# A change to a kernel

A Trainium2 kernel in raw Bass. Each change is traced through the code before it is run; then its result is given, and at the end why.

## The inputs

From the reference program:

~~~python
D_MODEL = 1024
BATCH = 1
SEQ = 512
DEPTH = 1
CTX_LEN = 256
GRID_W = 64
N_MIXERS = 2
EPS = 1e-6
N_MOD = 6
HG_EXPAND = 128
HG_HEADS = D_MODEL // HG_EXPAND
HG_DV = D_MODEL // HG_HEADS
HG_CHUNK = 64
N_HG_PROJ = 5
POOL_WINDOWS = (2, 4, 8, 16)
POOL_GROUPS = len(POOL_WINDOWS)
POOL_GDIM = D_MODEL // POOL_GROUPS
N_EXPERTS = 16
N_EXPERT_GROUPS = 4
EXPERTS_PER_GROUP = N_EXPERTS // N_EXPERT_GROUPS
TOP_K = 2
D_EXPERT = 256
DEPTH_2 = 2
CHUNK = 64
N_CONV_LAYERS = (DEPTH_2 + 1) // 2
N_GDN_LAYERS = DEPTH_2 // 2
CONV_WIDTH = 3
GDN_HEADS = 8
GDN_HEAD_DIM = D_MODEL // GDN_HEADS
GDN_QK_DIM = GDN_HEADS * GDN_HEAD_DIM
GDN_V_DIM = GDN_HEADS * GDN_HEAD_DIM
GDN_CONV_WIDTH = 4
GDN_IN_DIM = 2 * GDN_QK_DIM + 2 * GDN_V_DIM + 2 * GDN_HEADS
N_GROUPS = 8
EXPERTS_PER_GROUP_2 = 8
N_EXPERTS_2 = N_GROUPS * EXPERTS_PER_GROUP_2
D_EXPERT_2 = D_MODEL // 4
D_SHARED = D_MODEL // 2
MOE_BLOCK = 128
NORM_EPS = 1e-6
_drawn_inputs = setup_inputs
def setup_inputs(seed=0):
    out = dict(first_inputs(seed))
    for name, value in second_inputs(seed + 1).items():
        if name != "x":
            out[name + "_2"] = value
    return out
def setup_inputs(seed=0):
    import zlib
    import numpy as np
    out = dict(_drawn_inputs(seed))
    spreads = {}
    factors = {'ctx': 27.267,
     'c_ctx': 6.793,
     'hg_lb_bwd': 2.975,
     'gdn_norm_w_2': 14.11,
     'moe_group_b_2': 5.052,
     'moe_expert_b_2': 5.57,
     'hg_lb_fwd': 4.157}
    for name, (base, spread) in spreads.items():
        noise = np.random.default_rng([zlib.crc32(name.encode()), seed]).standard_normal(out[name].shape)
        drawn = base * np.exp(spread * noise) if base else spread * noise
        out[name] = __import__('jax').numpy.asarray(drawn.astype(out[name].dtype))
    for name, factor in factors.items():
        out[name] = (out[name] * factor).astype(out[name].dtype)
    return out
~~~

## The kernel

This version passes the check below. Parts that the changes do not touch are left out, as marked.

~~~python
F = 1024
# ... lines 2 to 8 stand in the diff
    f32 = mybir.dt.float32
    i32 = mybir.dt.int32
# ... lines 11 to 16 stand in the diff
        return ctx.enter_context(nc.sbuf_tensor(name, shape, dt))
    def sem(name):
        return ctx.enter_context(nc.semaphore(name))
    class Queue:
        def __init__(self, name, chained):
            self.sem, self.n, self.ops, self.chained, self.first = sem(name), 0, [], chained, []
            self.outer = None
        def put(self, fn, waits=(), mark=True):
            waits = list(waits) + self.first
            self.first = []
# ... lines 27 to 33 stand in the diff
                self.n += 1
                self.ops[-1][2] = (self.sem, 1)
            return (self.sem, self.n)
        def begin(self):
            self.last()
            self.outer, self.ops, self.before = self.ops, [], self.n
# ... lines 40 to 46 stand in the diff
    SPQ = Queue("s_sp", False)
    QS = (SPQ, PEQ, VEQ, GPQ, ACQ)
    class Dma:
        def __init__(self, name, queue, n, once=False):
            self.q, self.sems, self.n, self.once = queue, [sem(f"{name}{i}") for i in range(n)], 0, once
        def put(self, fn, waits=()):
            s = self.sems[self.n % len(self.sems)]
            turn = self.n // len(self.sems)
            self.n += 1
            waits = list(waits) + ([(s, 16 * turn)] if turn else [])
            if self.q.chained and self.q.n:
# ... lines 58 to 64 stand in the diff
            return [(s, 16 * ((self.n - i + k - 1) // k)) for i, s in enumerate(self.sems) if self.n > i]
# ... lines 66 to 72 stand in the diff
    def A(fn, *w):
        return ACQ.put(fn, w)
    def G(fn, *w):
        return GPQ.put(fn, w)
    def mm(o, l, r, st, sp, *w):
        PEQ.put(lambda e: e.matmul(o, l, r, start=st, stop=sp), w, mark=None)
    def tr(o, i, *w):
        PEQ.put(lambda e: e.transpose(o, i, ident[:, :]), w, mark=None)
    def act(o, i, f, *w, **kw):
        return A(lambda e: e.activation(o, i, f, **kw), *w)
    def tables():
        ACQ.put(lambda e: e.preload_act_table_set("natural_log_exp_and_others"), mark=False)
    def tt(Q, o, a, b, op, *w):
        return Q(lambda e: e.tensor_tensor(o, a, b, op), *w)
    def ts(Q, o, a, s1, s2, op0, op1, *w):
        if s2 is None:
            return Q(lambda e: e.tensor_scalar(o, a, s1, None, op0), *w)
        return Q(lambda e: e.tensor_scalar(o, a, s1, s2, op0, op1), *w)
    def stt(o, a, s, b, op0, op1, *w):
        return V(lambda e: e.scalar_tensor_tensor(o, a, s, b, op0, op1), *w)
    def red(o, a, op, *w):
        return V(lambda e: e.tensor_reduce(o, a, AX, op), *w)
    def cp(Q, o, a, *w):
        return Q(lambda e: e.tensor_copy(o, a), *w)
# ... lines 97 to 102 left out
    ar = sb("arena", [128, 32256])
    ident, ones, triS, b64 = (sb(n, [128, 128]) for n in ("ident", "ones", "triS", "b64"))
    mf = sb("mf", [128, 128])
    mfi, mbi = sb("mfi", [128, 128], i32), sb("mbi", [128, 128], i32)
    mbc, mbsc, idc = (sb(n, [128, 64]) for n in ("mbc", "mbsc", "idc"))
# ... lines 108 to 114 stand in the diff
    sc = sb("sc", [128, 24])
    mod1 = sb("mod1", [128, 96])
    mod2 = sb("mod2", [128, 96])
    nrm = sb("nrm", [128, 64])
# ... lines 119 to 131 left out
    def bc(a, *shape):
        return a.to_broadcast([a.shape[0], *shape])
    class Bank:
        def __init__(self, i):
            self.i, self.ap, self.free = i, PS[:, i, :], (VEQ.sem, 0)
# ... lines 137 to 140 left out
        def get(self):
            self.n += 1
            return self.which[(self.n - 1) % len(self.which)]
    allb = Banks(banks)
    EXTRA = {8: 14336, 9: 29768}
    class Unit:
        done = None
    class Ring:
        def __init__(self, slots, held):
            self.slots, self.n, self.held = slots, 0, held
        def load(self, src, k, reg=None):
            s = self.slots[self.n % len(self.slots)]
            self.n += 1
            u = Unit()
            u.ap = (ring[:, s * 2048:(s + 1) * 2048] if s < RINGN else view(EXTRA[s], 2048)).rearrange("p (k n) -> p k n", k=k)
            before = self.held.get(s)
            self.held[s] = u
            waits = [lambda: before.done] if before else []
            dst = u.ap
            u.ready = RD.put(lambda e: e.dma_start(dst, src(e) if callable(src) else src), waits)
            return u
        def cols(self, w, c0):
            return self.load(w[:, c0:c0 + 256].rearrange("(k p) n -> p k n", p=128), 8)
    R = Ring(list(range(RINGN)), {})
# ... lines 165 to 196 left out
    ioti = view(0, 128).bitcast(i32)
    G(lambda e: e.iota(ioti, pattern=[[1, 128]], base=0, channel_multiplier=0))
# ... lines 199 to 206 stand in the diff
    z0 = V(lambda e: e.memset(stage, 0.0))
    rows = lambda v: v.rearrange("(r p) -> r p", p=128)
    loads = []
# ... lines 210 to 228 left out
    b0.free = act(cols[:, :], b0.ap, ACT.Copy, PEQ.last())
# ... lines 230 to 236 left out
    at = 0
    vl = []
    for name, src in (("gnorm", I["hg_gnorm"][0]), ("gdn_norm", I["gdn_norm_w_2"][0]), ("rb", I["router_b"]),
                      ("gb0", I["moe_group_b_2"][0]), ("eb0", I["moe_expert_b_2"][0]),
                      ("gb1", I["moe_group_b_2"][1]), ("eb1", I["moe_expert_b_2"][1]),
                      ("alog", I["gdn_a_log_2"][0]), ("dt", I["gdn_dt_bias_2"][0])):
        n = src.shape[0]
        ROWV[name] = vec[:, at:at + n]
# ... lines 245 to 253 stand in the diff
        b = turn.get()
        for r_ in range(2):
            for j in range(4):
                mm(b.ap[32 * j:32 * j + 32, 0:256], crep[which][:, 4 * r_ + j, :], un.ap[:, 4 * r_ + j, :],
                   r_ == 0, r_ == 1, un.ready, crep_done, b.free)
        un.done = PEQ.last()
# ... lines 260 to 265 stand in the diff
        mread[i] = pk = PEQ.last()
        t3 = mtmp[:, 0:2 * nv].rearrange("p (f v) -> p f v", v=nv)
        b.free = red(t3, b.ap[:, 0:256].rearrange("p (f j v) -> p f v j", j=4, v=32)[:, :, 0:nv, :], ALU.add, pk)
# ... lines 269 to 280 stand in the diff
        return cp(V, dst[:, 8:16], mod[:, 8 * ch:8 * ch + 8])
    ab(ABS1[:, 0:16], colA[:, N1:N1 + 8], m1[:, :, 1], 0)
    ab1 = ab(ABS1[:, 16:32], colA[:, N1:N1 + 8], m1[:, :, 0], 0)
    def rstd_of(dst, tiles, n, scratch, *w):
# ... lines 285 to 289 left out
        return act(s, s, ACT.Exp, scale=-0.5)
# ... lines 291 to 296 left out
    for k in range(8):
        b, b2 = allb.get(), allb.get()
# ... lines 299 to 302 left out
        pk = PEQ.last()
        b.free = ts(V, hT[:, k, 0:256], b.ap[:, 0:256], ABS1[:, k:k + 1], ABS1[:, 8 + k:9 + k], ALU.mult, ALU.add, pk)
        b2.free = act(hT[:, k, 256:768], b2.ap, ACT.Identity, pk, ab1, scale=ABS1[:, 16 + k:17 + k], bias=ABS1[:, 24 + k:25 + k])
# ... lines 306 to 310 left out
    act(lt, lt, ACT.Exp, scale=-1.0)
    j = act(lt, lt, ACT.Ln, bias=ones[:, 0:1])
    ts(V, la, nd, 0.0, None, ALU.max, None)
    tt(V, la, la, lt, ALU.add, j)
    tt(V, lbm, la, nd, ALU.subtract)
# ... lines 316 to 321 stand in the diff
    og = view(16384, 4, F)
    for u in range(4):
        un = R.cols(w_in, F + 256 * u)
        for p in range(3):
            b = allb.get()
            for t in (2 * p, 2 * p + 1):
                for k in range(8):
                    mm(b.ap[:, (t % 2) * 256:(t % 2) * 256 + 256], hT[:, k, t * 128:(t + 1) * 128], un.ap[:, k, :],
                       k == 0, k == 7, un.ready, b.free)
            pk = PEQ.last()
            b.free = cp(V, v[:, 2 * p:2 * p + 2, 256 * u:256 * u + 256], b.ap.rearrange("p (t n) -> p t n", t=2), pk)
        un.done = pk
# ... lines 334 to 343 stand in the diff
        qt_.append(view(o, 512))
        kt_.append(view(o + 512, 512))
        kd.append(view(o + 1024, 768))
# ... lines 347 to 352 left out
    T = [view(P0 + 7168 + 768 * i, 768) for i in range(6)]
# ... lines 354 to 359 left out
    M_ = {}
# ... lines 361 to 375 left out
        un.done = PEQ.last()
# ... lines 377 to 385 left out
    def elem(it):
# ... lines 387 to 414 left out
        end = c5[:, :, 63:64] if d == 0 else c5[:, :, 0:1]
        x0 = tt(V, ch(T[0][:, 0:512]), c5[:, 4:12, :], bc(ref, 8, 64), ALU.subtract, j)
        x4 = tt(G, ch(T[4]), bc(end, 12, 64), c5, ALU.subtract, cum)
        e1 = act(T[1][:, 0:512], T[0][:, 0:512], ACT.Exp, x0)
# ... lines 419 to 431 left out
    def body(it):
# ... lines 433 to 436 left out
        made = (M_["ve", it], M_["ge", it])
# ... lines 438 to 441 left out
        pk = PEQ.last()
# ... lines 443 to 451 left out
        ba.free = k1 = cp(V, kz[64:128, 0:4, 1, :], a4[64:128])
        act(kz[0:64, 4:6, 0, :], b4[0:64], ACT.Copy, pk)
        bb.free = k2 = act(kz[64:128, 4:6, 1, :], b4[64:128], ACT.Copy)
        m, o, src = (mfi, mbi)[d], scT[d], bs.ap.rearrange("p (t c) -> p t c", c=128)
        bs.free = sco = V(lambda e, o=o, m=m, src=src: e.copy_predicated(o, bc(m[:, :].unsqueeze(1), 4, 128), src), ps_)
# ... lines 457 to 459 left out
        for s0 in (0, 4, 8):
# ... lines 461 to 465 left out
            for x_, n in enumerate(part):
                s_ = s0 + x_
                kv = b.ap[:, x_ * 128:(x_ + 1) * 128]
                if s_ < 3:
                    dst = Stm[:, s_ % 2, :]
                else:
                    dst = Sall[:, s_ - 3 if d == 0 else 10 - s_, :]
# ... lines 473 to 488 left out
        b3 = b.ap.rearrange("p (t c) -> p t c", c=128)
# ... lines 490 to 495 left out
    def ada_units(n):
        for _ in range(n):
            i, u = ada.pop(0)
            if i < 0:
# ... lines 500 to 505 stand in the diff
            pass
        if it == 0:
            for _ in elem(0):
                pass
    for it in range(16):
# ... lines 511 to 522 left out
        step(E)
        step(B)
# ... lines 525 to 530 stand in the diff
            b = allb.get()
            for t in (2 * p, 2 * p + 1):
                for k in range(8):
                    mm(b.ap[:, (t % 2) * 256:(t % 2) * 256 + 256], hT[:, k, 256 + t * 128:256 + (t + 1) * 128],
                       un.ap[:, k, :], k == 0, k == 7, un.ready, b.free)
            pk = PEQ.last()
            o = sg[:, 2 * p:2 * p + 2, 256 * u:256 * u + 256]
            b.free = act(o, b.ap.rearrange("p (t n) -> p t n", t=2), ACT.Silu, pk, M_["pe", 15])
        un.done = pk
    for t in range(4):
        o = sg[:, t, :].rearrange("p (h d) -> p h d", d=128)
        tt(G, o, o, bc(ROWV["gnorm"].unsqueeze(1), 8, 128), ALU.mult, ACQ.last())
# ... lines 543 to 549 stand in the diff
    jx = LD.put(lambda e: e.dma_start(x, I["x"][0].rearrange("(t p) d -> p t d", p=128)), barrier())
    for t in range(4):
# ... lines 552 to 560 left out
        last = []
# ... lines 562 to 584 left out
    def out_proj(aT, w, kt, evac, *waits):
        for u in range(4):
            un = R.cols(w, 256 * u) if kt == 8 else None
            for p in range(2):
                b = allb.get()
                for t in (2 * p, 2 * p + 1):
                    for k in range(8):
                        mm(b.ap[:, (t % 2) * 256:(t % 2) * 256 + 256], aT[:, k, t * 128:(t + 1) * 128], un.ap[:, k, :],
                           k == 0, k == 7, un.ready, b.free, *waits)
# ... lines 594 to 601 left out
    def add_gated(u, p, b, pk):
        o = tmpo[:, cnt[0] % 2]
        cnt[0] += 1
        fr = tt(V, o, b, bc(grow[:, 256 * u:256 * u + 256].unsqueeze(1), 2, 256), ALU.mult, pk, gr)
        xs = x[:, 2 * p:2 * p + 2, 256 * u:256 * u + 256]
        tt(V, xs, xs, o, ALU.add, jx)
# ... lines 608 to 613 stand in the diff
    XG = [view(16384 + 1024 * i, F) for i in range(3)]
    XGT = [view(19456 + 1024 * i, 8, 128) for i in range(2)]
    SG = [view(21504 + 256 * i, 256) for i in range(2)]
    AA = [view(22016 + 256 * i, 256) for i in range(2)]
    AT = [view(22528 + 256 * i, 2, 128) for i in range(2)]
    YB = [view(23040 + 1024 * i, F) for i in range(2)]
    GROW, DIAG = view(25088, F), view(26112, F)
    SHA = view(27136, 4, 512)
    WR = view(29184, 8, 73)
    RTX = view(29768, 2048)
# ... lines 624 to 632 stand in the diff
            n = 1
            for s in shape:
                n *= s
            o = view(rt[0], *shape)
            rt[0] += n
            assert rt[0] <= 14336
            return o if dt is None else o.bitcast(dt)
# ... lines 640 to 647 left out
        zx = [G(lambda e, o=o: e.memset(o, 0.0)) for o in XG][-1]
# ... lines 649 to 657 left out
        pk = PEQ.last()
        L = tmp(4, NR)
        b3 = b.ap[:, 0:4 * NR].rearrange("p (t n) -> p t n", n=NR)
# ... lines 661 to 726 left out
        for t in range(5):
            o = b.ap[:, t * NE:(t + 1) * NE]
            for s in range(min(t, 3) + 1):
                mm(o, triS[:, :] if s == t else ones[:, :], M[:, s, :], s == 0, s == min(t, 3), j, b.free)
# ... lines 731 to 738 stand in the diff
        pp, ee, oo, bb, ff, hh = (tmp(4, 2) for _ in range(6))
        pos3 = b.ap[:, 0:4 * NE].rearrange("p (t n) -> p t n", n=NE)
        for n, oh in enumerate((oh1, oh2)):
            tt(V, cand, oh, pos3, ALU.mult)
            red(pp[:, :, n], cand, ALU.add)
            tt(V, cand, oh, bc(iota[:, 0:NE].unsqueeze(1), 4, NE), ALU.mult)
            red(ee[:, :, n], cand, ALU.add)
            tt(V, cand, oh, bc(ovs.unsqueeze(1), 4, NE), ALU.mult)
# ... lines 747 to 754 stand in the diff
        stt(oo, bb, float(NE - 1), oo, ALU.add, ALU.add)
# ... lines 756 to 761 stand in the diff
            V(lambda e: e.tensor_single_scalar(hi, hi, 1, ALU.bitwise_and))
            cp(V, ff, hi)
# ... lines 764 to 771 stand in the diff
        tt(V, ob3, bc(iota[:, 0:NB].unsqueeze(1), 8, NB), bc(f8(ee).unsqueeze(2), 8, NB), ALU.is_equal)
        o4 = RTX[:, 0:8 * NB].rearrange("p (t n) -> p t n", t=4)
        tt(V, o4, o4, bc(tok1[:, :].unsqueeze(2), 4, 2 * NB), ALU.mult)
# ... lines 775 to 778 left out
        pk = PEQ.last()
        tk, tz = tmp(NB), tmp(NB)
        idx = tmp(NB, dt=i32)
        cp(V, tk, b.ap[:, 0:NB], pk)
        b.free = VEQ.last()
# ... lines 784 to 787 left out
        big = RTX[:, 0:NOV * NE].rearrange("p (j e) -> p j e", e=NE)
# ... lines 789 to 796 left out
        def shared_steps():
# ... lines 798 to 823 left out
            for t in range(4):
                for n in range(2):
                    b = allb.get()
                    for k in range(4):
                        un = dn[k // 2]
                        mm(b.ap, SHA[:, k, t * 128:(t + 1) * 128], un.ap[:, k % 2, n * 512:(n + 1) * 512],
                           k == 0, k == 3, un.ready, b.free, sh)
                    pk = PEQ.last()
# ... lines 832 to 851 stand in the diff
                ba.free = ts(V, XGT[i][:, k, :], ba.ap[:, k * 128:(k + 1) * 128], ab[:, k:k + 1], ab[:, 8 + k:9 + k],
                             ALU.mult, ALU.add, pk, free["xgt"][i])
            for k in range(4, 8):
                bb.free = act(XGT[i][:, k, :], bb.ap[:, (k - 4) * 128:(k - 3) * 128], ACT.Identity, pk, free["xgt"][i],
                              scale=ab[:, k:k + 1], bias=ab[:, 8 + k:9 + k])
            st[n] = (ba.free, bb.free)
        regs, count = {}, {}
        def unit_srcs(n):
            out_ = []
            for u in range(G_ * n, G_ * n + G_):
                if u < NE:
                    srcs = [w[u].rearrange("(k p) n -> p k n", p=128) for w in (wg, wu, wd)]
                else:
                    jj = u - NE
                    def dyn(w, key, jj=jj):
                        def src(e):
                            if key == 0:
                                regs[jj] = e.value_load(eii[0:1, jj:jj + 1], min_val=0, max_val=NE - 1)
                            return w[bass.ds(regs[jj], 1)].rearrange("a (k p) n -> p (a k) n", p=128)
                        return src
                    srcs = [dyn(wg, 0), dyn(wu, 1), dyn(wd, 2)]
# ... lines 873 to 938 stand in the diff
        for q in QS:
            q.put(fetch, [ei_done], mark=False)
        for j in range(NV):
# ... lines 942 to 958 stand in the diff
            else:
                j = stt(XN[:, t, :], ybuf[2 * t], w12[:, t, 0:1], XN[:, t, :], ALU.mult, ALU.add, gm[2 * t])
            j = stt(XN[:, t, :], ybuf[2 * t + 1], w12[:, t, 1:2], XN[:, t, :], ALU.mult, ALU.add, gm[2 * t + 1])
# ... lines 962 to 974 left out
    def post_norm(y, grow, gr, *w):
        r = rstd_of(rs, [y[:, t, :] for t in range(4)], F, DIAG, *w)
        for t in range(4):
            stt(y[:, t, :], y[:, t, :], rs[:, t:t + 1], grow, ALU.mult, ALU.mult, r, gr)
# ... lines 979 to 984 stand in the diff
        for s in range(2):
            ab(abn[i][s], colD[:, 32 * i + 16 * s:32 * i + 16 * s + 8], m2[i], 3 * s)
            tt(V, gts[i][s], m2[i][:, 24 * s + 16:24 * s + 24], colD[:, 32 * i + 16 * s + 8:32 * i + 16 * s + 16], ALU.mult)
    def pre_norm(ab, dst):
        r = rstd_of(rs, [x[:, t, :] for t in range(4)], F, DIAG, VEQ.last())
# ... lines 990 to 995 stand in the diff
    U = [view(17408 + 512 * i, 512) for i in range(2)]
    wc = I["conv_in_w_2"][0]
# ... lines 998 to 1017 left out
    def keep_rows(u, p, b, pk):
        o = XN[:, 2 * p:2 * p + 2, 256 * u:256 * u + 256]
        return act(o, b, ACT.Copy, pk) if p else cp(V, o, b, pk)
# ... lines 1021 to 1030 stand in the diff
    r = rstd_of(rs, [x[:, t, :] for t in range(4)], F, DIAG, VEQ.last())
    for t in range(4):
        j = ts(V, x[:, t, :], x[:, t, :], rs[:, t:t + 1], None, ALU.mult, None, r, xs)
# ... lines 1034 to 1038 left out
    jb = LD.put(lambda e: e.dma_start(WBA, wi[:, 4096:4112].rearrange("(k p) n -> p k n", p=128)), barrier())
    Uu = view(8192, 4, F)
    nwT = view(12288, 8, 512)
    qdT = view(16384, 8, 512)
# ... lines 1043 to 1063 left out
        un.done = pk
# ... lines 1065 to 1072 left out
    pk = PEQ.last()
    ba = tl(4, 16)
    b.free = cp(V, ba, b.ap[:, 0:64].rearrange("p (t n) -> p t n", n=16), pk)
    beta, gg, g1, gc, gk, egc = (tl(4, 8) for _ in range(6))
# ... lines 1077 to 1081 left out
    act(g1, g1, ACT.Exp, scale=-1.0)
# ... lines 1083 to 1093 left out
    pk = PEQ.last()
    cp(V, gc.rearrange("p t h -> p (t h)"), b.ap[:, 0:32], pk)
    b.free = j = tt(V, gk.rearrange("p t h -> p (t h)"), b.ap[:, 32:64], gc.rearrange("p t h -> p (t h)"), ALU.subtract)
# ... lines 1097 to 1099 left out
    decs = tl(8, 8)
    bar = barrier()
    R.slots, R.n = [0, 1, 2, 3], 0
    tq = [0]
    def rtl(*shape):
        n = 1
        for s in shape:
            n *= s
        v_ = ring[:, 8192 + tq[0]:8192 + tq[0] + n]
        tq[0] += n
        assert tq[0] <= 8192
        if len(shape) == 1:
            return v_
        return v_.rearrange("p (a b) -> p a b", a=shape[0])
    held = [R.held[s] for s in (4, 5, 6, 7)]
    freed = [lambda u=u: u.done for u in held]
    for q in (VEQ, ACQ, GPQ):
        q.first = q.first + freed
    Ts = [[rtl(512) for _ in range(3)] for _ in range(2)]
# ... lines 1119 to 1124 stand in the diff
    gdu = {}
    HV = (slice(0, 64), slice(64, 128))
    b3 = lambda b: b.ap.rearrange("p (t c) -> p t c", c=128)
    c3 = lambda b: b.ap[:, 0:256].rearrange("p (t c) -> p t c", c=64)
# ... lines 1129 to 1134 stand in the diff
                gdu[s] = R.cols(wi, F * s + 128 * h)
        off = 128 * (h % 2)
        conv = []
        for s, dst in enumerate(Ts[h % 2]):
# ... lines 1139 to 1146 left out
            for i in (2, 1, 0):
                w = 3 - i
                j = stt(dst[:, w:512], b.ap[:, 0:512 - w], gcw(i, ft), dst[:, w:512], ALU.mult, ALU.add, j)
            b.free = j
            conv.append(j)
# ... lines 1152 to 1157 stand in the diff
        for n, (sc_, eb) in enumerate(((128.0, 1), (1.0, 0))):
            dst = Ts[h % 2][n]
            j = act(RR, dst, ACT.Square)
# ... lines 1161 to 1174 left out
    def turned(src, dst, *w):
        b = sbk.get()
        for t in range(4):
# ... lines 1178 to 1202 stand in the diff
            for t in range(4):
                for n, hv in enumerate(HV):
                    c = slice(t * 128 + 64 * n, t * 128 + 64 * n + 64)
# ... lines 1206 to 1217 stand in the diff
            for t in range(4):
# ... lines 1219 to 1240 stand in the diff
        bkr.free = rv = tt(V, kde[:, :, hc], b3(bkr), bc(gk[:, :, h:h + 1], 4, 128), ALU.mult)
        yield
        b.free = jx = tt(V, XX, XX, c3(b), ALU.add, p1)
        b = sbk.get()
        p1 = quads(b, DC, XX, jx)
        yield
        b.free = jm = tt(V, XX, XX, c3(b), ALU.subtract, p1)
        for i in (1, 2, 3):
# ... lines 1249 to 1251 left out
            p1 = quads(b, DC, XX, jl)
# ... lines 1253 to 1255 left out
            p1 = quads(b, MM, YY, jmt, jy)
# ... lines 1257 to 1264 left out
        pk = PEQ.last()
        b.free = act(Uu[:, :, hc], b3(b), ACT.Copy, pk)
# ... lines 1267 to 1275 left out
        for _ in g:
            pass
    for h in range(8):
        N = norm(h + 1) if h < 7 else iter(())
        P = pre(h + 2) if h < 6 else iter(())
        for _ in sol(h):
            next(N, None)
            next(P, None)
        for g in (N, P):
# ... lines 1285 to 1290 stand in the diff
    fill(S_, 0.0)
    jv = fill(vn, 0.0)
# ... lines 1293 to 1303 left out
        pk = PEQ.last()
# ... lines 1305 to 1316 left out
        fr[B_] = [js]
        jv = po
# ... lines 1319 to 1324 stand in the diff
        j = act(sq, oR[:, t, :], ACT.Square)
        red(hs[:, t, :], sq.rearrange("p (h d) -> p h d", d=128), ALU.add, j)
    j = rsqrt(small[:, 96:128], 128, VEQ.last())
# ... lines 1328 to 1331 left out
    end = barrier()
    x2 = LD.put(lambda e: e.dma_start(x, x_d.rearrange("(t p) d -> p t d", p=128)), end)
    R.slots, R.n = [4, 5, 6, 7, 0, 1, 2, 3], 0
    for s in (4, 5, 6, 7):
        u = Unit()
        u.done = end
        R.held[s] = u
    mo = transposed(oR, OT, jz)
    j = barrier()
    gr = row_of(gts[1][0], GROW, DIAG)
# ... lines 1342 to 1347 stand in the diff
    ends = AD.marks()
    def emit(q, tailw=()):
        def waits_of(eng, waits, seen):
            need = {}
            for w in waits:
# ... lines 1353 to 1359 left out
        def run(eng, ops, seen):
            for op in ops:
                if op[0] is None:
                    _, over, inner, made = op
# ... lines 1364 to 1367 left out
                    with eng.Else():
                        for s, before, n in made:
                            if before:
# ... lines 1371 to 1379 stand in the diff
            run(eng, q.ops, {})
            for s, n in tailw:
# ... lines 1382 to 1410 left out
~~~

## The check

Each version is built for the chip and then run in the instruction-level simulator with its race detector on. The run must end, and the outputs must be finite and agree with the reference within bounds. A version can fail by a data race, a semaphore race, a deadlock, NaN or inf, wrong values, a read of memory that it has not written, or a refusal by the build. The simulator fills memory that was never written with NaN and refuses most reads of bytes that still belong to an earlier tile.

## Change 1, to the kernel above

~~~diff
--- before.py
+++ after.py
@@ -2,7 +2,7 @@
 NTOK = 512
 NCTX = 256
 EPS = 1e-6
-def program(nc, I, out):
+def program(nc, I, out, dump=None, trace=None):
     import concourse.bass as bass
     from concourse import mybir
     from contextlib import ExitStack
@@ -11,6 +11,7 @@
     ACT = mybir.ActivationFunctionType
     ALU = mybir.AluOpType
     AX = mybir.AxisListType.X
+    PH = ['start']
     ctx = ExitStack()
     ctx.__enter__()
     def sb(name, shape, dt=f32):
@@ -27,7 +28,7 @@
             if self.chained and self.n:
                 waits.append((self.sem, self.n))
             self.n += bool(mark)
-            self.ops.append([fn, waits, (self.sem, 1) if mark else mark])
+            self.ops.append([fn, waits, (self.sem, 1) if mark else mark, PH[0]])
             return (self.sem, self.n)
         def last(self):
             if self.ops and self.ops[-1][0] is not None and self.ops[-1][2] is None:
@@ -40,7 +41,7 @@
         def end(self, over):
             self.last()
             made = [(self.sem, self.before, self.n - self.before)] if self.n > self.before else []
-            made += [(i[2][0], i[3], 16) for i in self.ops if i[2] and i[2][1] == 16 and i[3] is not None]
+            made += [(i[2][0], i[4], 16) for i in self.ops if i[2] and i[2][1] == 16 and i[4] is not None]
             self.outer.append([None, over, self.ops, made])
             self.ops, self.outer = self.outer, None
     PEQ, VEQ, ACQ, GPQ = Queue("s_pe", False), Queue("s_ve", True), Queue("s_ac", True), Queue("s_gp", True)
@@ -58,7 +59,7 @@
                 waits.append((self.q.sem, self.q.n))
             waits += self.q.first
             self.q.first = []
-            self.q.ops.append([fn, waits, (s, 16), None if self.once else 16 * turn])
+            self.q.ops.append([fn, waits, (s, 16), PH[0], None if self.once else 16 * turn])
             return (s, 16 * (turn + 1))
         def marks(self):
             k = len(self.sems)
@@ -66,7 +67,7 @@
     RINGN = 8
     RD = Dma("d_ring", SPQ, RINGN)
     LD = Dma("d_ld", SPQ, 12)
-    AD = Dma("d_act", ACQ, 4)
+    AD = Dma("d_act", ACQ, 8)
     GD = Dma("d_gp", GPQ, 8)
     def V(fn, *w):
         return VEQ.put(fn, w)
@@ -108,7 +109,7 @@
     levc = [sb(f"lev{n}", [128, 64]) for n in (8, 16, 32, 64)]
     smask = sb("smask", [128, 768])
     iota = sb("iota", [128, 128])
-    thr = sb("thr", [128, 16])
+    thr = sb("thr", [128, 24])
     epsc = sb("epsc", [128, 2])
     tok1 = sb("tok1", [128, 4])
     cols = sb("cols", [128, 512])
@@ -199,8 +200,8 @@
     cp(G, iota[:, :], ioti)
     G(lambda e: e.iota(ioti[:, 0:4], pattern=[[128, 4]], base=1, channel_multiplier=1))
     cp(G, tok1[:, :], ioti[:, 0:4])
-    ts(G, thr[:, 0:8], iota[:, 1:9], 64.0, None, ALU.mult, None)
-    ts(G, thr[:, 8:16], iota[:, 1:9], 128.0, None, ALU.mult, None)
+    ts(G, thr[:, 0:16], iota[:, 1:17], 40.0, None, ALU.mult, None)
+    ts(G, thr[:, 16:24], iota[:, 1:9], 128.0, None, ALU.mult, None)
     consts = GPQ.last()
     crep = [view(15104 + 256 * i, 8, 32) for i in range(2)]
     stage = view(16384, 4, 128)
@@ -245,9 +246,10 @@
         vl.append(LD.put(lambda e, o=ROWV[name], s=src: e.dma_start(o, s.partition_broadcast(128))))
         at += n
     V(lambda e: e.memset(small[:, 128:129], 0.0), *vl, b0.free)
+    PH[0] = 'mod1'
     mrows = [view(15616 + 256 * i, 256) for i in range(2)]
     mtmp = view(16128, 4)
-    mcount = [0]
+    mcount, mpend, mlast = [0], [], [None]
     mread = [(PEQ.sem, 0)] * 2
     def mod_unit(w, u, which, nv, bias, dest, turn, ring_):
         un = ring_.cols(w, 256 * u)
@@ -260,6 +262,13 @@
         i = mcount[0] % 2
         mcount[0] += 1
         b.free = j = act(mrows[i], b.ap[:, 0:256], ACT.Copy, un.done, mread[i])
+        mod_flush()
+        mpend.append(lambda: mod_turn(i, j, u, nv, bias, dest, turn))
+    def mod_flush():
+        while mpend:
+            mlast[0] = mpend.pop()()
+        return mlast[0]
+    def mod_turn(i, j, u, nv, bias, dest, turn):
         b = turn.get()
         for f in range(2):
             tr(b.ap[:, f * 128:(f + 1) * 128], mrows[i][:, f * 128:(f + 1) * 128], j, b.free)
@@ -269,12 +278,14 @@
         return tt(V, dest[:, 2 * u:2 * u + 2, :], t3, bc(bias[:, 2 * u:2 * u + 2].unsqueeze(2), 2, nv), ALU.add)
     m1 = mod1[:, :].rearrange("p (f v) -> p f v", v=2)
     m2 = [mod2[:, 48 * i:48 * i + 48] for i in range(2)]
+    PH[0] = 'norm1'
     xl = view(20480, 4, F)
     xc = view(24576, 2, F)
     jc = LD.put(lambda e: e.dma_start(xc, I["ctx"][0].rearrange("(t p) d -> p t d", p=128)))
     jl = LD.put(lambda e: e.dma_start(xl, I["x"][0].rearrange("(t p) d -> p t d", p=128)))
     for u in range(8):
         mod_unit(I["w_mod"][0], u, 0, 2, colA[:, BM:BM + 48], m1, allb, R)
+    mod_flush()
     ABS1 = small[:, 0:48]
     def ab(dst, g, mod, ch):
         stt(dst[:, 0:8], mod[:, 8 * ch + 8:8 * ch + 16], 1.0, g, ALU.add, ALU.mult)
@@ -316,6 +327,7 @@
     ts(V, la, la, -1.0, None, ALU.mult, None)
     ts(V, lbm, lbm, -1.0, None, ALU.mult, None)
     barrier()
+    PH[0] = 'vg'
     w_in = I["hg_w_in"][0]
     v = view(6144, 6, F)
     sg = view(12288, 4, F)
@@ -334,10 +346,10 @@
     zrow = view(16384, F)
     zr = fill(zrow, 0.0)
     y_ds, zd = {}, []
-    for ns, nv in ((16, 7), (32, 8)):
-        y_ds[ns] = o = nc.dram_tensor(f"y_d{ns}", ((ns + nv) * 128, F), f32, kind="Internal").ap()
-        zd.append(GD.put(lambda e, o=o, ns=ns, nv=nv: e.dma_start(
-            o[ns * 128:, :].rearrange("(t p) d -> p t d", p=128), bc(zrow.unsqueeze(1), nv, F)), [zr]))
+    for ne, c_, nov, p in ((16, 128, 7, 128), (64, 40, 26, 104)):
+        y_ds[ne] = o = nc.dram_tensor(f"y_d{ne}", ((ne + nov) * c_, F), f32, kind="Internal").ap()
+        zd.append(GD.put(lambda e, o=o[ne * c_:, :], p=p: e.dma_start(
+            o.rearrange("(t p) d -> p t d", p=p), bc(zrow[0:p].unsqueeze(1), o.shape[0] // p, F)), [zr]))
     P0 = 20480
     qt_, kt_, kd, qcz = [], [], [], []
     for o in (P0, 12288):
@@ -500,6 +512,7 @@
                 mod_unit(I["w_mod"][0], u, 0, 2, colA[:, BM:BM + 48], m1, pb, RA)
             else:
                 mod_unit(I["ada_w_2"][i], u, 1, 1, colB[:, 48 * i:48 * i + 48], m2[i].unsqueeze(2), pb, RA)
+    PH[0] = 'hgrn'
     R.slots, R.n = [0, 1, 2, 3, 4, 5], 0
     for it in (0, 1):
         for _ in proj(it):
@@ -525,6 +538,7 @@
         step(P)
         step(E)
         step(B)
+    mod_flush()
     for u in range(4):
         un = R.cols(w_in, 4 * F + 256 * u)
         for p in range(2):
@@ -543,7 +557,10 @@
     tables()
     ab(ABS1[:, 32:48], colA[:, N2:N2 + 8], m1[:, :, 0], 3)
     barrier()
+    if dump:
+        dump("o", og)
     R.slots, R.n = list(range(RINGN)), 0
+    PH[0] = 'hgout'
     hs = small[:, 96:128].rearrange("p (t h) -> p t h", h=8)
     oT = view(6144, 8, 512)
     x = view(0, 4, F)
@@ -608,6 +625,8 @@
         return fr
     out_proj(oT, I["hg_w_out"][0], 8, add_gated, *mo)
     barrier()
+    if dump:
+        dump("x1", x)
     xn_d = nc.dram_tensor("xn_d", (NTOK, F), f32, kind="Internal").ap()
     XN, H2T = view(4096, 4, F), view(8192, 8, 512)
     RT0 = 12288
@@ -624,9 +643,12 @@
     RTY = view(31816, 64)
     def moe(layer, NE, ab, wg, wu, wd, shared, gate_col):
         G_ = 1 if layer < 0 else 2
-        C, NS, NV = 128 // G_, NE // G_, (7, 8)[G_ - 1]
-        NB, NOV, y_d = NS + NV, NV * G_, y_ds[NS]
-        th = thr[:, 8:15] if G_ == 1 else thr[:, 0:7]
+        W, C, NTH, NOV = ((128, 128, 3, 7), (64, 40, 12, 26))[G_ - 1]
+        NS, NV = NE // G_, NOV // G_
+        NB, y_d = NS + NV, y_ds[NE]
+        NY = (NE + NOV) * C
+        th = thr[:, 16:16 + NTH] if G_ == 1 else thr[:, 0:NTH]
+        PH[0] = f'moe{layer}r'
         NR = 16 if layer < 0 else 73
         rt = [RT0]
         def tmp(*shape, dt=None):
@@ -731,8 +753,8 @@
         pk = PEQ.last()
         nov, ove, ovs, cn = tmp(NE), tmp(NE), tmp(NE), tmp(NE)
         cp(V, cn, b.ap[:, 4 * NE:5 * NE], pk)
-        big = RTX[:, 0:NE * 7].rearrange("p (e n) -> p e n", n=7)
-        tt(V, big, bc(cn.unsqueeze(2), NE, 7), bc(th.unsqueeze(1), NE, 7), ALU.is_gt)
+        big = RTX[:, 0:NE * NTH].rearrange("p (e n) -> p e n", n=NTH)
+        tt(V, big, bc(cn.unsqueeze(2), NE, NTH), bc(th.unsqueeze(1), NE, NTH), ALU.is_gt)
         red(nov, big, ALU.add)
         V(lambda e: e.tensor_tensor_scan(ove, ones[:, 0:NE], nov, 0.0, ALU.mult, ALU.add))
         tt(V, ovs, ove, nov, ALU.subtract)
@@ -747,8 +769,8 @@
             red(oo[:, :, n], cand, ALU.add)
         b.free = VEQ.last()
         f8 = lambda a: a.rearrange("p t n -> p (t n)")
-        big = RTX[:, 0:56].rearrange("p (e n) -> p e n", n=7)
-        tt(V, big, bc(f8(pp).unsqueeze(2), 8, 7), bc(th.unsqueeze(1), 8, 7), ALU.is_ge)
+        big = RTX[:, 0:8 * NTH].rearrange("p (e n) -> p e n", n=NTH)
+        tt(V, big, bc(f8(pp).unsqueeze(2), 8, NTH), bc(th.unsqueeze(1), 8, NTH), ALU.is_ge)
         red(f8(bb), big, ALU.add)
         stt(pp, bb, -float(C), pp, ALU.mult, ALU.add)
         ts(V, ff, bb, 1.0, None, ALU.min, None)
@@ -756,6 +778,8 @@
         tt(V, oo, oo, ee, ALU.subtract)
         tt(V, oo, oo, ff, ALU.mult)
         tt(V, ee, ee, oo, ALU.add)
+        yi = tmp(4, 2, dt=i32)
+        stt(yi, ee, float(C), pp, ALU.mult, ALU.add)
         if G_ == 2:
             hi = hh.bitcast(i32)
             cp(V, hi, ee)
@@ -764,8 +788,6 @@
             tt(V, ee, ee, ff, ALU.subtract)
             ts(V, ee, ee, 0.5, None, ALU.mult, None)
             stt(pp, ff, float(C), pp, ALU.mult, ALU.add)
-        yi = tmp(4, 2, dt=i32)
-        stt(yi, ee, 128.0, pp, ALU.mult, ALU.add)
         ohb = RTX[:, 0:8 * NB].rearrange("p (t n k) -> p t n k", n=2, k=NB)
         ohp = RTX[:, 8 * NB:8 * NB + 1024].rearrange("p (t n k) -> p t n k", n=2, k=128)
         ob3, op3 = ohb.rearrange("p t n k -> p (t n) k"), ohp.rearrange("p t n k -> p (t n) k")
@@ -832,20 +854,22 @@
                     o = XN[:, t, n * 512:(n + 1) * 512]
                     b.free = ts(V, o, b.ap, sgate[:, t:t + 1], None, ALU.mult, None, pk, xd)
                     yield
-        free = dict(xg=[zx] * 3, xgt=[zx] * 2, at=[zx] * 2, yb=[None] * 2, sg=[zx] * 2)
+        PH[0] = f'moe{layer}b'
+        free = dict(xg=[zx] * 3, xgt=[zx] * 2, at=[zx] * 2, yb=[None] * 2, sg=[zx] * 2, aa=[zx] * 2)
         gath, st = {}, {}
         OD = Dma(f"d_ov{layer + 1}_", GPQ, NV, once=True)
         def gather(n):
             i = n % 3
             gath[n] = (GD if n < NS else OD).put(lambda e: e.indirect_dma_start(
-                out=XG[i], out_offset=None, in_=xn_d, in_offset=bass.IndirectOffsetOnAxis(ap=idx[:, n:n + 1], axis=0),
+                out=XG[i][0:G_ * C], out_offset=None, in_=xn_d,
+                in_offset=bass.IndirectOffsetOnAxis(ap=idx[0:G_ * C, n:n + 1], axis=0),
                 bounds_check=NTOK - 1, oob_is_err=False), [idx_done, xd, free["xg"][i]])
         def turn(n):
             i = n % 2
             ba, bb = allb.get(), allb.get()
             for k in range(8):
                 b = (ba, bb)[k // 4]
-                tr(b.ap[:, (k % 4) * 128:(k % 4) * 128 + 128], XG[n % 3][:, k * 128:(k + 1) * 128], gath[n], b.free)
+                tr(b.ap[:, (k % 4) * 128:(k % 4) * 128 + 128], XG[n % 3][:, k * 128:(k + 1) * 128], b.free, gath[n])
             pk = PEQ.last()
             free["xg"][n % 3] = pk
             for k in range(4):
@@ -873,66 +897,80 @@
                 out_.append(srcs)
             return out_
         units = {}
-        def loads(n):
+        def loads(n, ws):
             srcs = unit_srcs(n)
-            units[n] = [[R.load(srcs[h][w], (8, 8, 2)[w]) for h in range(G_)] for w in range(3)]
-        hs2 = [slice(C * h, C * h + C) for h in range(G_)]
-        def experts(n, more):
+            for w in ws:
+                units[n, w] = [R.load(srcs[h][w], (8, 8, 2)[w]) for h in range(G_)]
+        hs2 = [slice(W * h, W * h + W) for h in range(G_)]
+        aas = {}
+        def gate_up(n):
             i = n % 2
-            gu, dd = units[n][0:2], units[n][2]
+            gu = units[n, 0], units[n, 1]
             bg, bu = allb.get(), allb.get()
             for w, b in enumerate((bg, bu)):
                 for k in range(8):
                     for h in range(G_):
-                        mm(b.ap[hs2[h], 0:256], XGT[i][:, k, hs2[h]], gu[w][h].ap[:, k, :],
+                        mm(b.ap[hs2[h], 0:256], XGT[i][:, k, C * h:C * h + W], gu[w][h].ap[:, k, :],
                            k == 0, k == 7, gu[w][h].ready, b.free, *st[n])
                 for h in range(G_):
                     gu[w][h].done = PEQ.last()
             free["xgt"][i] = pk = PEQ.last()
             bg.free = s = act(SG[i], bg.ap[:, 0:256], ACT.Silu, gu[0][0].done, free["sg"][i])
-            bu.free = aa = tt(V, AA[i], SG[i], bu.ap[:, 0:256], ALU.mult, pk, s)
-            free["sg"][i] = aa
-            more()
+            bu.free = aas[n] = free["sg"][i] = tt(V, AA[i], SG[i], bu.ap[:, 0:256], ALU.mult, pk, s, free["aa"][i])
+        def hidden(n):
+            i = n % 2
             b = allb.get()
             for f in range(2):
-                tr(b.ap[:, f * 128:(f + 1) * 128], AA[i][:, f * 128:(f + 1) * 128], aa, b.free)
-            pk = PEQ.last()
-            b.free = at = cp(V, AT[i], b.ap[:, 0:256].rearrange("p (f s) -> p f s", s=128), pk, free["at"][i])
+                tr(b.ap[:, f * 128:(f + 1) * 128], AA[i][:, f * 128:(f + 1) * 128], aas[n], b.free)
+            free["aa"][i] = pk = PEQ.last()
+            b.free = aas[n] = cp(V, AT[i], b.ap[:, 0:256].rearrange("p (f s) -> p f s", s=128), pk, free["at"][i])
+        def down(n):
+            i = n % 2
+            dd = units[n, 2]
             bn = [allb.get(), allb.get()]
             for f in range(2):
                 b = bn[f]
                 for k in range(2):
                     for h in range(G_):
                         mm(b.ap[hs2[h], :], AT[i][:, k, hs2[h]], dd[h].ap[:, k, f * 512:(f + 1) * 512],
-                           k == 0, k == 1, dd[h].ready, b.free, at)
+                           k == 0, k == 1, dd[h].ready, b.free, aas[n])
                 PEQ.last()
             pk = PEQ.last()
             for h in range(G_):
                 dd[h].done = pk
             free["at"][i] = pk
-            before = [free["yb"][i]] if free["yb"][i] else []
+            before = free["yb"][i] or []
             bn[0].free = e0 = cp(V, YB[i][:, 0:512], bn[0].ap, pk, *before)
             bn[1].free = e1 = act(YB[i][:, 512:1024], bn[1].ap, ACT.Copy, pk, *before)
-            free["yb"][i] = AD.put(lambda e: e.dma_start(y_d[n * 128:(n + 1) * 128, :], YB[i]), [e0, e1])
+            free["yb"][i] = [AD.put(lambda e, h=h: e.dma_start(
+                y_d[(G_ * n + h) * C:(G_ * n + h + 1) * C, :], YB[i][W * h:W * h + C, :]), [e0, e1]) for h in range(G_)]
         for n in range(3):
             gather(n)
-        loads(0)
-        loads(1)
+        loads(0, (0, 1))
+        loads(1, (0, 1))
         S = shared_steps() if shared is not None else iter(())
         next(S, None)
         turn(0)
         for n in range(NS):
-            def more(n=n):
-                if n + 3 < NS:
-                    gather(n + 3)
-                if n + 1 < NS:
-                    turn(n + 1)
-            experts(n, more)
-            if n + 2 < NS:
-                loads(n + 2)
+            gate_up(n)
+            if n:
+                hidden(n - 1)
+            if n + 3 < NS:
+                gather(n + 3)
+            if n + 1 < NS:
+                turn(n + 1)
+            if n:
+                loads(n - 1, (2,))
+                down(n - 1)
+            if 0 < n < NS - 1:
+                loads(n + 1, (0, 1))
             next(S, None)
+        hidden(NS - 1)
         for _ in S:
             pass
+        loads(NS - 1, (2,))
+        down(NS - 1)
+        PH[0] = f'moe{layer}o'
         barrier()
         def fetch(e):
             count[e] = e.value_load(nvi[0:1, 0:1], min_val=0, max_val=NOV)
@@ -942,17 +980,20 @@
             for q in QS:
                 q.begin()
             gather(NS + j)
-            loads(NS + j)
+            loads(NS + j, (0, 1, 2))
             turn(NS + j)
-            experts(NS + j, lambda: None)
+            gate_up(NS + j)
+            hidden(NS + j)
+            down(NS + j)
             for q in QS:
                 q.end(lambda e, j=j: count[e] > G_ * j)
         tables()
         done = barrier()
+        PH[0] = f'moe{layer}c'
         ybuf = [view(o + 1024 * i, F) for o in (8192, 16384) for i in range(4)]
         gm = [GD.put(lambda e, i=i: e.indirect_dma_start(
             out=ybuf[i], out_offset=None, in_=y_d, in_offset=bass.IndirectOffsetOnAxis(ap=yi[:, i // 2, i % 2:i % 2 + 1], axis=0),
-            bounds_check=NB * 128 - 1, oob_is_err=False), done) for i in range(8)]
+            bounds_check=NY - 1, oob_is_err=False), done) for i in range(8)]
         for t in range(4):
             if shared is None:
                 j = ts(V, XN[:, t, :], ybuf[2 * t], w12[:, t, 0:1], None, ALU.mult, None, gm[2 * t])
@@ -979,6 +1020,9 @@
             j = tt(V, x[:, t, :], x[:, t, :], y[:, t, :], ALU.add)
         return j
     moe(-1, 16, ABS1[:, 32:48], I["moe_w_gate"][0], I["moe_w_up"][0], I["moe_w_down"][0], None, m1[:, 40:48, 0])
+    if dump:
+        dump("x2", x)
+    PH[0] = 'b2'
     abn = [[nrm[:, 32 * i + 16 * s:32 * i + 16 * s + 16] for s in range(2)] for i in range(2)]
     gts = [[small[:, 192 + 16 * i + 8 * s:200 + 16 * i + 8 * s] for s in range(2)] for i in range(2)]
     for i in range(2):
@@ -990,6 +1034,7 @@
         for t in range(4):
             j = ts(V, XN[:, t, :], x[:, t, :], rs[:, t:t + 1], None, ALU.mult, None, r)
         return transposed(XN, dst, j, ab=ab)
+    PH[0] = 'conv'
     h0 = pre_norm(abn[0][0], H2T)
     YT = view(12288, 8, 512)
     CG = [view(16384 + 512 * i, 512) for i in range(2)]
@@ -1021,10 +1066,15 @@
     out_proj(YT, I["conv_out_w_2"][0], 8, keep_rows, VEQ.last())
     post_norm(XN, GROW, gr, VEQ.last())
     barrier()
+    if dump:
+        dump("x3", x)
     def moe2(i):
         moe(i, 64, abn[i][1], I["moe_w_gate_2"][i], I["moe_w_up_2"][i], I["moe_w_down_2"][i],
             (I["shared_w_gate_2"][i], I["shared_w_up_2"][i], I["shared_w_down_2"][i]), gts[i][1])
     moe2(0)
+    if dump:
+        dump("x4", x)
+    PH[0] = 'gdn0'
     x_d = nc.dram_tensor("x_d", (NTOK, F), f32, kind="Internal").ap()
     xs = AD.put(lambda e: e.dma_start(x_d.rearrange("(t p) d -> p t d", p=128), x), [VEQ.last()])
     hG = view(4096, 8, 512)
@@ -1119,6 +1169,7 @@
     XP = rtl(512)
     bv, bk = rtl(4, 128), rtl(4, 128)
     DC, DS, NN, NT, P2, PT, P4, XQ, XX, MM, YY = (rtl(4, 64) for _ in range(11))
+    DCs = [rtl(4, 64) for _ in range(2)]
     GR = tl(512)
     RR = tl(512)
     gcw = lambda i, f: colC[:, 24 * i + f:24 * i + f + 1]
@@ -1129,6 +1180,7 @@
     m3 = lambda m: bc(m[:, :].unsqueeze(1), 4, 64)
     pbk, sbk = Banks(banks[0:3]), Banks(banks[3:8])
     H_ = {}
+    PH[0] = 'head'
     def pre(h):
         if h % 2 == 0:
             for s in range(3):
@@ -1152,6 +1204,16 @@
         H_["conv", h] = conv
         yield
     def norm(h):
+        DX = DCs[h % 2]
+        j = tt(G, XP.rearrange("p (t c) -> p t c", c=128), bc(mf[:, :].unsqueeze(1), 4, 128), bc(gg[:, :, h:h + 1], 4, 128), ALU.mult, *bar)
+        b = pbk.get()
+        mm(b.ap, ones[:, :], XP, True, True, j, b.free)
+        pk = PEQ.last()
+        for n, hv in enumerate(HV):
+            j = tt(V, DX[hv], bc(gc[hv, :, h:h + 1], 4, 64), b3(b)[hv, :, 64 * n:64 * n + 64], ALU.subtract, pk, *bar)
+        b.free = act(qdT[:, h, :], b.ap, ACT.Exp, j)
+        ts(V, DX, DX, 0.0, None, ALU.min, None)
+        H_["decay", h] = act(DX, DX, ACT.Exp, VEQ.last())
         conv = H_["conv", h]
         made = [act(dst, dst, ACT.Silu, j) for dst, j in zip(Ts[h % 2], conv)]
         tables()
@@ -1178,25 +1240,15 @@
             for hv in HV:
                 mm(b.ap[hv, t * 64:(t + 1) * 64], src[hv, t, :], ident[hv, hv], True, True, b.free, *w)
         pk = PEQ.last()
-        b.free = act(dst, c3(b), ACT.Copy, pk, VEQ.last())
+        b.free = cp(V, dst, c3(b), pk)
         return b.free
     def sol(h):
         hc = slice(128 * h, 128 * h + 128)
         TQ, TK, TV = Ts[h % 2]
+        DX, je = DCs[h % 2], H_["decay", h]
         mq, mk, mv = H_["made", h]
         end = H_.get(("end", h - 1), bar[0])
-        j = tt(G, XP.rearrange("p (t c) -> p t c", c=128), bc(mf[:, :].unsqueeze(1), 4, 128), bc(gg[:, :, h:h + 1], 4, 128), ALU.mult, end, *bar)
-        b = sbk.get()
-        mm(b.ap, ones[:, :], XP, True, True, j, b.free)
-        pk = PEQ.last()
-        yield
-        for n, hv in enumerate(HV):
-            j = tt(V, DC[hv], bc(gc[hv, :, h:h + 1], 4, 64), b3(b)[hv, :, 64 * n:64 * n + 64], ALU.subtract, pk, end)
-        qd = act(qdT[:, h, :], b.ap, ACT.Exp, j)
-        b.free = qd
-        ts(V, DC, DC, 0.0, None, ALU.min, None)
-        je = act(DC, DC, ACT.Exp, VEQ.last())
-        cp(V, decs[:, h, :], qdT[:, h, 63:512:64], qd)
+        cp(V, decs[:, h, :], qdT[:, h, 63:512:64], je)
         jq = tt(G, qdT[:, h, :], qdT[:, h, :], TQ, ALU.mult, VEQ.last(), mq)
         bq, bk2 = sbk.get(), sbk.get()
         for b, l in ((bk2, TK), (bq, TQ)):
@@ -1206,12 +1258,12 @@
                     mm(b.ap[hv, t * 64:(t + 1) * 64], l[:, c], TK[:, c], True, True, mq, mk, b.free)
             PEQ.last()
         ps_ = PEQ.last()
-        yield
-        tt(V, DC, DC, m3(mbc), ALU.mult, je)
-        tt(V, DS, DC, m3(mbsc), ALU.mult)
+        tt(V, DX, DX, m3(mbc), ALU.mult, je)
+        tt(V, DS, DX, m3(mbsc), ALU.mult)
         tt(V, DS, DS, bc(beta[:, :, h:h + 1], 4, 64), ALU.mult)
+        yield
         bk2.free = jn = tt(V, NN, c3(bk2), DS, ALU.mult, ps_)
-        bq.free = j = tt(V, XQ, c3(bq), DC, ALU.mult)
+        bq.free = j = tt(V, XQ, c3(bq), DX, ALU.mult)
         jt = turned(NN, NT, jn)
         bvr, bkr = sbk.get(), sbk.get()
         for b, src in ((bvr, TV), (bkr, TK)):
@@ -1219,22 +1271,24 @@
                 tr(b.ap[:, t * 128:(t + 1) * 128], src[:, t * 128:(t + 1) * 128], mv, b.free)
         pk = PEQ.last()
         H_["read", h] = [pk, jq]
-        jd = tt(V, DC, NN, m3(levc[0]), ALU.mult)
+        jd = tt(V, DC, NN, m3(levc[0]), ALU.mult, end)
         yield
         jdt = tt(V, PT, NT, m3(levc[0]), ALU.mult, jt)
         b, b2 = sbk.get(), sbk.get()
         p1 = quads(b, PT, DC, jd, jdt)
-        b.free = j2 = act(P2, c3(b), ACT.Copy, p1)
+        b.free = j2 = cp(V, P2, c3(b), p1)
         p2 = quads(b2, DC, PT)
         yield
         b2.free = j2t = cp(V, NT, c3(b2), p2)
         tt(V, XX, NT, m3(idc), ALU.add, end)
         b = sbk.get()
         p1 = quads(b, P2, NT, j2, j2t)
-        b.free = j4 = act(P4, c3(b), ACT.Copy, p1)
+        j4 = p1
+        bP4 = b
         bvr.free = tt(V, bv, b3(bvr), bc(beta[:, :, h:h + 1], 4, 128), ALU.mult, pk, end)
         yield
-        tt(V, XX, XX, P4, ALU.add, j4)
+        j4 = cp(V, P4, c3(bP4), j4)
+        bP4.free = tt(V, XX, XX, P4, ALU.add)
         b = sbk.get()
         p1 = quads(b, P2, P4, j4)
         tt(V, bk, b3(bkr), bc(egc[:, :, h:h + 1], 4, 128), ALU.mult, pk)
@@ -1285,6 +1339,7 @@
             for _ in g:
                 pass
     barrier()
+    PH[0] = 'rec'
     oR = view(4096, 4, F)
     S_, Sd, vn = (ring[:, 8192 + 1024 * i:9216 + 1024 * i] for i in range(3))
     s3 = lambda a: a.rearrange("p (h d) -> p h d", d=128)
@@ -1319,6 +1374,9 @@
     for b in banks:
         b.free = VEQ.last()
     barrier()
+    if dump:
+        dump("og", oR)
+    PH[0] = 'gdnout'
     OT = view(12288, 8, 512)
     for t in range(4):
         sq = view(20480 + 1024 * t, F)
@@ -1342,6 +1400,8 @@
     out_proj(OT, I["gdn_out_w_2"][0], 8, keep_rows, *mo)
     post_norm(XN, GROW, gr, VEQ.last(), x2)
     barrier()
+    if dump:
+        dump("x5", x)
     moe2(1)
     fin = AD.put(lambda e: e.dma_start(out[0].rearrange("(t p) d -> p t d", p=128), x), [VEQ.last()])
     block = ctx.enter_context(nc.Block())
@@ -1371,9 +1431,11 @@
                                 eng.wait_ge(s, before)
                             eng.sem_inc(s, n)
                     continue
-                fn, waits, inc = op[:3]
+                fn, waits, inc, ph = op[:4]
                 waits_of(eng, waits, seen)
                 i = fn(eng)
+                if trace and i is not None:
+                    trace(i, ph)
                 if inc:
                     i.then_inc(*inc)
         def go(eng):
~~~

### Trace

1. Diff inventory.
- `Queue.put`/`Dma.put` add `PH[0]` at op[3]; the DMA turn moves to op[4]. `end`, `run` and `trace`/`dump` follow.
- `AD` goes from 4 to 8 semaphores; `thr` is 24 wide.
- `mod_unit` is split: `mod_turn` (`mrows`, `mtmp`, a bank) is deferred through `mpend`/`mod_flush`.
- `y_ds` is rekeyed and resized, with zero fill in 104- or 128-row pieces.
- `moe` gets W=64, C=40, NTH=12, NOV=26; `yi` moves before the parity split.
- Gathers, XGT slices and y stores change; `experts` becomes `gate_up`, `hidden` and `down`.
- GDN: decay moves to `norm` with `DCs`, and copies move from ACT to V.

2. Queue records. Plain ops have four fields and DMA ops five. `end` tests `i[2][1] == 16` before `i[4]`, so a plain op never reaches index 4. The outer record `[None, over, self.ops, made]` still unpacks into four. Printed semaphores: 5+8+12+8+8, plus OD 7+13+13, make 74 of the 256 on the core, of which some are reserved.

3. Is NOV=26 enough? There are 512*2 = 1024 assignments and each overflow count is #(cn > 40k). Experts with 481, 481 and 62 give 12+12+1 = 25; 24 experts with 41 give 24. cn=512 needs k up to 12, which NTH has. For C=128: 385+385+254 give 3+3+1 = 7, equal to NOV. `big` needs 64*12=768 and 26*64=1664 words against 2048. The `tmp` total rests partly on left-out lines; NB grows only 40 to 45.

4. y rows. `stt(yi, ee, float(C), pp, ...)` runs before `ee` is halved, so rows are block*40+rank. The store writes `(G_*n+h)*C`, the same unit. Zero fill: 26*40=1040=104*10; 7*128=896=128*7. Every row below (64+26)*40=3600 is written or zeroed.

5. XGT slices. h=0 uses columns 0:64, h=1 columns 40:104. Gather fills XG rows 0:80, and `zx` zeroed the rest, so columns 80 to 103 are finite. Outputs land at partitions 0:64 and 64:128, stored 0:40 and 64:104. The two groups share a bank but sit in different quadrants, and the Trainium skill's PSUM page makes zero regions per bank × quadrant. Legal.

6. MoE pipeline. At n=0, G0 and G1 fill 8 ring slots. At n=1, after `gate_up(1)`, D0 reuses G0's first two, then G2 takes slots last read by G0 and G1. At n=2, D1 replaces G1's up units, and G3 replaces D0 and G2's gate, already consumed. At n=31, D30 loads, then D31 after the loop. Each reuse waits on PE work placed earlier. `AA` is guarded by `free["aa"]`, `AT` by `free["at"]`, `YB` by a list of both stores. The shared loads are left out; `dn` spans many steps, which the earlier six-loads-a-trip ring could not hold either, so nothing is charged there.

7. GDN. In `norm(h+1)`, G rewrites XP without `end`. Does the PE read of XP in `norm(h)` precede it? `sol(h)` first emits `cp(V, decs..., je)` and then `jq` on G with `VEQ.last()`; `je` follows V, which waited for that matmul's `pk`. The next G write is chained behind `jq`, so XP is ordered. DC is now guarded by `end` at `jd`. NN's PE read in `turned` is followed by a V copy waiting on `pk`. XQ's last reader is in left-out lines. P4's bank is freed by the V add before the next `sbk.get()`.

8. Deferred `mod_turn`: buffers. `mrows[i]` waits `mread[i]`; unit n-2's turn was emitted during unit n-1, so that value is current. The last unit stays in `mpend` until a flush. For the first eight, the flush precedes `ab`, and V is chained.

9. The second flush stands after the 16-trip loop, directly before the gate loop that fills `sg`. It emits PE transposes, V `red` into `mtmp`, then V `tt(... t3 ...)` reading `mtmp`. `mtmp = view(16128, 4)`. `sg = view(12288, 4, F)` spans 12288 to 16383, so `mtmp` lies inside it: t=3, column 768, first written at u=3, p=1 (12288+3072+768 = 16128).

10. What orders that ACT write after the V read? Its waits, ScalarE's own chain aside, are `pk` and `M_["pe", 15]`. The latter precedes the flush in PE order. `pk` follows matmuls waiting on `b.free`; the turn's bank carries `b.free = red(...)`, value r on `s_ve`. The eight (u, p) passes take the eight banks once each, so PE may observe r. The `tt` has value r+1, and no bank carries it. `un.ready` comes from ring loads waiting on PE units. No V op lies between the flush and this write, and `barrier()` comes afterwards.

11. Correction to a possible reading of step 10: `mrows`, also under `sg`, is safe, since its PE transposes precede `pk`. The `red` write is ordered through the bank. Only the final `tt` read is loose. Earlier, the turn was emitted inside the unit, within the loop, where following chained V work of the bodies could cover it; now the last turn always falls behind `M_["pe", 15]`.

12. Weighing. The MoE resize, ring order and stores close on printed lines. The leftover is the read of `mtmp[:, 0:2]` on VectorE against the Silu write of `sg[:, 2:4, 768:1024]` on ScalarE, with no semaphore path from value r+1. In time the read would finish far ahead, so values should stay right, but a detector working by ordering should report it. The forecast is a data race there, with doubt over how strictly the detector judges such a distant pair.

Verdict before the run: it fails with a data race (chance of passing: 40 in 100).

### Result

The version failed with a data race.

~~~text
RaceCondition: Single-core race (core 0)
WRITE(arena) without proper synchronization with prior op READ(arena) which is DVE instruction #579, but this WRITE is only synchronized with DVE instructions through #578.
Prior Instruction I-17413 : DVE TensorTensor wait:S[s_ve]>=578 out=[dt.float32@mod2_set+94:[[96, 128], [1, 2]]] in=[dt.float32@arena_set+16128:[[32256, 128], [1, 2]], dt.float32@cols_set+222:[[512, 128], [1, 2]]] op=AluOpType.add  update:S[s_ve]++1
Current Instruction I-24437 : ACT Activation wait:S[s_ac]>=372 out=[dt.float32@arena_set+15104:[[32256, 128], [1024, 2], [1, 256]]] in=[dt.float32@PS_set+2048:[[4096, 128], [1, 512]], 0, 1, 0] func=ActivationFunctionType.Silu  update:S[s_ac]++1
~~~

## Trying a fix

Steps 9 and 10 found it. DVE instruction #579 is the last turn's `tt`, reading `mtmp` at 16128; the Silu at 15104 (u=3, p=1) covers that address but is synchronized only through #578, the `red`. The Silu must wait for the value that `mod_flush` keeps in `mlast[0]`.

~~~diff
--- before.py
+++ after.py
@@ -550,5 +550,5 @@
             pk = PEQ.last()
             o = sg[:, 2 * p:2 * p + 2, 256 * u:256 * u + 256]
-            b.free = act(o, b.ap.rearrange("p (t n) -> p t n", t=2), ACT.Silu, pk, M_["pe", 15])
+            b.free = act(o, b.ap.rearrange("p (t n) -> p t n", t=2), ACT.Silu, pk, M_["pe", 15], mlast[0])
         un.done = pk
     for t in range(4):
~~~

The flush stands before the gate loop, so `mlast[0]` is the mark of the final `tt`, and every Silu write of `sg` now follows it. That `tt` depends on nothing in the gate loop, so no cycle arises. No space or semaphore is added. The remaining risk is a second fault hidden behind this one, in the routed blocks or the reordered GDN solve, where some lines are left out; the printed orderings there close. Chance of passing: 82 in 100.

The patched version passed the check.

The run confirms that the wait on `mlast[0]` closes the race and that no second fault shows in this check; it was not run on a chip. The patch cures the fault. Only the Silu at u=3, p=1 touches `mtmp`, so the seven earlier Silus get a wait that they do not need. The change is otherwise kept.

## Why change 1 failed

The rule, from message and code: a write must be ordered after the last read of its bytes, not after the op before it. ScalarE's own order says nothing of VectorE. In the passing kernel the turn ran inside `mod_unit`, so later loop work likely covered the read; those lines are left out.

On a chip the engines are likewise unsynchronised, as the Trainium skill's architecture page states, so the hazard is real. The read would very likely finish long before the matmuls of the gate loop do.

The trace in hindsight. Steps 9 and 10 decided it, and both hold: `mtmp` inside `sg`, and a `tt` at r+1 that no bank carries. The message gives r = 578, and it settles step 12's doubt about how strictly the detector judges a distant pair. Recounted: 74 semaphores, 25 and 7 overflow blocks, 3600 rows, NB 45. Step 11's account of the earlier protection rests on left-out loop bodies, as do the `tmp` total in step 3, the shared loads in step 6 and XQ's last reader in step 7; the patched version keeps those places unchanged and passed.

To carry over. When a change defers a helper's last ops past a loop, check every scratch region they read against the buffers written next, and require that the write be ordered after the last reader, by a wait on its own token or on one that is ordered after it, since a bank's `free` may cover only the op before it.
